# A change to a kernel

A Trainium2 kernel in raw Bass. Each change is traced through the code before it is run; then its result is given, and at the end why.

## The inputs

From the reference program:

~~~python
D_MODEL = 1024
BATCH = 1
SEQ = 256
DEPTH = 1
RET_WIDTH = D_MODEL
RET_HEADS = 8
RET_HEAD_DIM = RET_WIDTH // RET_HEADS
RET_CHUNK = 128
ROPE_BASE = 10000.0
LRU_WIDTH = D_MODEL
LRU_BLOCKS = 8
LRU_BLOCK_DIM = LRU_WIDTH // LRU_BLOCKS
LRU_C = 8.0
CONV_WIDTH = 4
MIX_WIDTH = RET_WIDTH + LRU_WIDTH
IN_SPLITS = (RET_WIDTH, 2 * RET_WIDTH, 3 * RET_WIDTH, 4 * RET_WIDTH, 4 * RET_WIDTH + LRU_WIDTH)
IN_WIDTH = 4 * RET_WIDTH + 2 * LRU_WIDTH
NORM_EPS = 1e-6
DEPTH_2 = 2
CTX_LEN = 256
GRID_W = 64
N_BRANCH = 3
BRANCH_W = D_MODEL // 2
HEAD_DIM = 64
ML_HEADS = 4
ML_HEAD_DIM = BRANCH_W // ML_HEADS
ML_CHUNK = 64
GQA_HEADS = BRANCH_W // HEAD_DIM
GQA_KV_HEADS = 2
GQA_GROUP = GQA_HEADS // GQA_KV_HEADS
NA_HEADS = BRANCH_W // HEAD_DIM
NA_WIN_R = 8
NA_WIN_C = 16
Q_BLOCK = 128
ROPE_THETA = 10000.0
FFN_DIM = ((8 * D_MODEL // 3 + 127) // 128) * 128
CONV_K = 3
EPS = 1e-6
IN_SPLITS_2 = tuple(sum(IN_SIZES[:i + 1]) for i in range(len(IN_SIZES) - 1))
def setup_inputs(seed=0):
    out = dict(first_inputs(seed))
    for name, value in second_inputs(seed + 1).items():
        if name != "x":
            out[name + "_2"] = value
    return out
def setup_inputs(seed=0):
    import zlib
    import numpy as np
    out = dict(_drawn_inputs(seed))
    spreads = {}
    factors = {'conv_b': 2.829,
     'gate_a_b': 34.225,
     'gate_x_b': 23.445,
     'g_post_ffn_2': 2.762,
     'g_ml_out_2': 3.097,
     'g_q_2': 8.0,
     'g_k_2': 8.0,
     'na_rpb_2': 25.557,
     'conv_b_2': 5.458}
    for name, (base, spread) in spreads.items():
        noise = np.random.default_rng([zlib.crc32(name.encode()), seed]).standard_normal(out[name].shape)
        drawn = base * np.exp(spread * noise) if base else spread * noise
        out[name] = jnp.asarray(drawn.astype(out[name].dtype))
    for name, factor in factors.items():
        out[name] = (out[name] * factor).astype(out[name].dtype)
    return out
~~~

## The kernel

This version passes the check below. Parts that the changes do not touch are left out, as marked.

~~~python
from contextlib import ExitStack
import numpy as np
import concourse.bass as bass
from concourse import mybir
F32 = mybir.dt.float32
F32R = mybir.dt.float32r
ACT = mybir.ActivationFunctionType
ALU = mybir.AluOpType
AX = mybir.AxisListType
P = 128
D = 1024
KD = D // P
T = 256
NT = T // P
TT = 2 * T
COLS = 512
KP = 2
RING = 4
# ... lines 19 to 23 left out
FIRST_MODS, APART = 16, 6
EARLY_MODS = FIRST_MODS + APART
BOTH_MODS = 2 * KD
EPS = 1e-6
HEADS = 8
MH = 4
AH = 8
# ... lines 31 to 33 left out
FB = FF // P
GRID = 64
WIN = 16
LAYERS = 2
# ... lines 38 to 72 left out
def stream():
# ... lines 74 to 77 left out
    for l in range(LAYERS):
        out += chunk("w_in_2", l, 0, 9)
        out += chunk("w_in_2", l, 9, 11) + chunk("w_branch", l, 0, 2, BW // P)
        for b in (1, 2):
            for half in range(2):
                out += chunk("w_in_2", l, 9 + 2 * b + half, 10 + 2 * b + half)
                out += chunk("w_branch", l, 2 * b + half, 2 * b + half + 1, BW // P)
        out += chunk("w_out_2", l, 0, 2)
        out += chunk("w_up", l, 0, FB // 2)
        out += chunk("w_down", l, 0, 2, FB)
    return out
def piece(name, l, c):
    return stream().index((name, l, c, 0))
# ... lines 91 to 97 stand in the diff
FIRST_UP = stream().index(("w_up", 0, 0, 0))
def mod_after():
    at = [5, 6, 7, 9, 12, 15, 18, 21, 24, 27, 30, 34, 37, 40, 42, 44]
# ... lines 101 to 120 left out
    before = (EARLY_MODS - slot + EARLY_SLOTS - 1) // EARLY_SLOTS
    return slot, before + n // MOD_SLOTS + 1, j - MOD_SLOTS if n >= MOD_SLOTS else slot + EARLY_SLOTS * (before - 1)
def build(nc, wst, mods_in, c_in, x_in, ctx_in, vec_in, tab_in, rot_in, decay_in, gatew_in, rowg_in, gout_in, bias_in, out, plan,
# ... lines 124 to 127 left out
    def sb(name, shape, at, dt=F32):
        return nc.alloc_sbuf_tensor_at(name, shape, dt, offset=base + int(at))
    resid = [sb("resid_c", [P, NT, D], 0), sb("resid_x", [P, NT, D], 8 * KB)]
# ... lines 131 to 133 left out
    w_hi = sb("w_hi", [P, RING, KP, COLS], 64 * KB, F32R)
    w_lo = sb("w_lo", [P, RING, KP, COLS], 80 * KB, F32R)
    R = 96 * KB
    C = R + 88.0625 * KB
    decay = sb("decay", [P, HEADS, T], 0)
    xT_hi = sb("xT_hi", [P, KD, T], 16 * KB, F32R)
    xT_lo = sb("xT_lo", [P, KD, T], 24 * KB, F32R)
# ... lines 141 to 149 left out
    sg = sb("sg", [P, NT, D], R + 56 * KB)
    glT = sb("glT", [P, HEADS, T], R + 73 * KB)
    rot = sb("rot", [P, 2, T], R + 81 * KB)
    rot_tmp = sb("rot_tmp", [P, 2, T], R + 83 * KB)
    sT = sb("sT", [P, 2, 3 * P], R + 85 * KB)
    xn1 = sb("xn1", [P, NT, D], R + 32 * KB)
# ... lines 156 to 158 left out
    S = R
# ... lines 160 to 193 left out
    at = [C]
# ... lines 195 to 202 left out
    modT = small("modT", [P, LAYERS, 48, 2])
# ... lines 204 to 209 left out
    gcol = small("gcol", [P, KD, 2])
    zero = small("zero", [P, 1])
    ss = small("ss", [P, 64])
    rs = small("rs", [P, 64])
    att = small("att", [P, 4, 4])
    eps = small("eps", [P, 1])
# ... lines 216 to 263 left out
    def shared(l, which):
        return l == 0 and which == "ffn"
    def halved(l, which):
        return l > 0 or which == "ffn"
    def ntmp_pair(l, which, gi, p):
        w = len(groups(l, which)[gi]) * P
        tmp = ntmp_low if l and which == "mix" else ptmp
        return tmp[:, p, 0:2 * w].rearrange("p (k t) -> p k t", k=2)
# ... lines 272 to 277 stand in the diff
        half = slice(h % 2 * HD, h % 2 * HD + HD)
        if kind == "ga":
            return (gqT_lo if lo else gqT_hi)[half, h // 2, cols]
        return nqT_lo[h // 2][half, cols] if lo else nqT_hi[half, h // 2, cols]
    def k_of(kind, lo, h, n):
        half = slice(h % 2 * HD, h % 2 * HD + HD)
# ... lines 284 to 335 left out
    bank = [es.enter_context(nc.psum_tensor(f"bank{b}", [P, 512], F32)) for b in range(8)]
# ... lines 337 to 339 left out
    hi_ready = es.enter_context(nc.semaphore("hi_ready"))
    lo_ready = es.enter_context(nc.semaphore("lo_ready"))
    piece_used = es.enter_context(nc.semaphore("piece_used"))
# ... lines 343 to 350 left out
    ctx_loaded = es.enter_context(nc.semaphore("ctx_loaded"))
# ... lines 352 to 357 left out
    gain_stored = es.enter_context(nc.semaphore("gain_stored"))
    gain_loaded = es.enter_context(nc.semaphore("gain_loaded"))
    class Counter:
        def __init__(self, name):
            self.name, self.sem, self.n = name, es.enter_context(nc.semaphore(name)), 0
        def next(self, key):
            self.n += 1
            plan[(self.name, key)] = (self.name, self.n)
            return self.sem, 1
        def at(self, key):
            assert planning or (self.name, key) in plan, (self.name, key)
            name, n = plan.get((self.name, key), (self.name, 1))
            return by_name[name], n
# ... lines 371 to 437 left out
    root_ready = Counter("root_ready")
    rows_ready = Counter("rows_ready")
# ... lines 440 to 445 stand in the diff
    right_ready = Counter("right_ready")
    yT_hi_ready = Counter("yT_hi_ready")
    yT_ready = Counter("yT_ready")
    gcol_ready = Counter("gcol_ready")
    stat_ready = Counter("stat_ready")
    zo_ready = Counter("zo_ready")
    eps_ready = Counter("eps_ready")
    signals = (acol_ready, blank_ready, gates_clear, gates_ready, ak_raw, ak_ready, aq_ready, bias_used, conv_done, conv_mid, conv_ready, exp_done,
               fT_hi_ready, fT_ready, ffn_prod, ffn_silu, floor_ready, gate_used, h1_ready, h1_squares, h1_sum, u1_ready, u1_squares, u1_sum, hT_hi_ready, hT_ready,
               hT_tmp_ready, k_ready, lam_ready, lam_scaled, log_ready, lru_a, lru_clamped, lru_e2, lru_gated, lru_hi,
# ... lines 456 to 462 stand in the diff
    turn = {"rot": 0, "acc": 0, "gemm": 0, "side": 0, "ret": 0, "score": 0, "turned": 0, "out": 0}
    pools = {"rot": [0, 1, 2, 3, 4, 5], "acc": [6, 7], "gemm": [0, 1, 2, 3], "side": [4, 5], "ret": [4, 5, 6, 7],
             "score": [4, 5], "turned": [6], "out": [7]}
    fills = [0] * 8
    pieces = [0]
    def take(pe, key, pool="rot"):
        b = pools[pool][turn[pool] % len(pools[pool])]
        turn[pool] += 1
        if uses[b]:
            pe.wait_ge(bank_drained[b], uses[b])
        uses[b] += 1
        plan[("bank", key)] = b, uses[b]
        return bank[b]
# ... lines 476 to 479 left out
    def filled(key):
        b = plan[("bank", key)][0]
        fills[b] += 1
        plan[("filled", key)] = ("bank", b, fills[b], pieces[0])
        return bank_filled[b], 1
    def psum(key):
        return bank[plan.get(("bank", key), (0, 1))[0]]
# ... lines 487 to 489 left out
    def drained_at(key):
        b, n = plan.get(("bank", key), (0, 1))
        return bank_drained[b], n
    def ffn_lag(l):
        last = l == LAYERS - 1
# ... lines 495 to 509 left out
        def next(self):
            return self.tell(self.chain, self.chain.n)
        def tell(self, counter, key):
            inc = counter.next(key)
            self.at = counter.name, counter.n
            return inc
# ... lines 516 to 519 left out
        def last(self):
            return by_name[self.at[0]], self.at[1]
        def mark(self, counter, key):
            plan[(counter.name, key)] = self.at
    A, W = Steps("act_chain"), Steps("dve_chain")
    with nc.Block() as block:
        @block.sync
        def _(sp):
            sp.dma_start(resid[1][:, 1, :], x_in[:, 1, :]).then_inc(x_loaded[1], 16)
            sp.dma_start(tab[:, 0:P], tab_in[:, 0:P]).then_inc(ident_loaded, 16)
            sp.dma_start(vec[:], vec_in).then_inc(vec_loaded, 16)
            def store_gain(l, which):
# ... lines 532 to 541 stand in the diff
                dst = gain_mix if which == "mix" else gain_ffn
                for c in range(2 if l == 0 else 1):
                    row = gain_rows[gain_index(l, which), c, :, :].rearrange("k p -> (k p)").unsqueeze(0)
# ... lines 545 to 553 stand in the diff
            for p in range(NPIECES):
                s = p % RING
                if p >= RING:
                    sp.wait_ge(lo_ready, p - RING + 1)
                sp.dma_start(w_raw[:, s, :], wst[p]).then_inc(raw_loaded[s], 16)
                if p in store_at:
                    store_gain(*store_at[p])
                if p in load_at:
                    load_gain(*load_at[p])
                if p == RING:
                    sp.dma_start(c_rows[:], c_in).then_inc(c_loaded, 16)
                if p == RING + 2:
                    sp.dma_start(rot[:], rot_in).then_inc(rot_loaded, 16)
                    sp.dma_start(tab[:, P:NTAB], tab_in[:, P:NTAB]).then_inc(tab_loaded, 16)
                if p == 2 * RING - 1:
                    sp.dma_start(gatew[:], gatew_in).then_inc(gatew_loaded, 16)
# ... lines 570 to 579 left out
        def _(pe):
            def gemm(banks, tiles, x_hi, x_lo, weights_stationary, beside=None, inputs=None,
# ... lines 582 to 589 left out
                for some, of in order:
                    for p in some:
# ... lines 592 to 598 left out
                        for key, subs in of:
# ... lines 600 to 614 left out
                            elif p == n - 1 and closes:
                                mm.then_inc(*filled(key))
                                b, count = plan[("filled", key)][1:3]
# ... lines 618 to 622 left out
            def blocks_T(key, n, x, xs):
                nt = xs.stop - xs.start
                per = 512 // nt
                return [((key, g), [(slice(j * nt, (j + 1) * nt), slice((g * per + j) * P, (g * per + j + 1) * P), xs)
                                    for j in range(per)]) for g in range(n // per)]
            def gemm_T(key, xs, x_hi, x_lo, n=4, tiles=KD, **more):
                gemm(blocks_T(key, n, None, xs), tiles, x_hi, x_lo, True, **more)
            def gemm_tok(key, tts, x_hi, x_lo, tiles=KD, cols=COLS, at=0, **more):
                per = 512 // cols
                banks = []
                for g in range(len(tts) // per):
                    banks.append(((key, g), [(slice(j * cols, (j + 1) * cols), slice(at, at + cols),
                                              slice(tts[g * per + j] * P, (tts[g * per + j] + 1) * P)) for j in range(per)]))
                gemm(banks, tiles, x_hi, x_lo, False, **more)
            pe.wait_ge(*blank_ready.at(0))
            for _ in range(WARM):
                pe.matmul(psum(("xT", 0))[:, 0:P], onrm[:, 0, 0:P], onrm[:, 0, 0:P], start=True, stop=True)
# ... lines 640 to 645 stand in the diff
                        mm = pe.transpose(ps[:, j * T + t * P:j * T + (t + 1) * P],
# ... lines 647 to 652 stand in the diff
                ps = take(pe, ("gate", n), "acc")
                pe.matmul(ps[:, 0:T], gatew[:, 0, n, :], xc[:, n, :], start=True, stop=True)
                mm = pe.matmul(ps[:, T:2 * T], gatew[:, 1, n, :], xc[:, n, :], start=True, stop=True)
                mm.then_inc(*filled(("gate", n)))
# ... lines 657 to 660 left out
            def ret_scores(h):
# ... lines 662 to 666 left out
                mm.then_inc(*filled(("rs", h)))
            def ret_out(h):
                pe.wait_ge(*drained_at(("rs", h)))
# ... lines 670 to 681 left out
            def norm_T(l, which, gi, pool="rot"):
# ... lines 683 to 686 left out
                for p in range(KD // 2):
                    if p % 2 == 0 and by_rows(l, which):
                        for t in of:
                            pe.wait_ge(*(right_ready if p else left_ready).at((l, which, t)))
# ... lines 691 to 700 left out
                    mm.then_inc(*filled(("nT", l, which, gi, p)))
                if gi and which == "ffn" and l != LAYERS - 1:
                    turn["rot"] -= KD // 2
            def gemm_by_groups(banks, l, which):
                at = pieces[0]
                n = KD // KP
# ... lines 707 to 713 stand in the diff
                        if gi == 0 and p == (n - 1 if shared(l, which) or late else n // 2):
                            norm_T(l, which, 1)
                        if gi == 0:
                            pieces[0] = at + p + 1
                            pe.wait_ge(hi_ready, at + p + 1)
                        pe.wait_ge(*hT_hi_ready.at((l, which, gi, p)))
                        turns = [(t, banks) for t in range(3)]
                        if shared(l, which) and p == 0:
                            turns = [(t, [bank_]) for bank_ in banks for t in range(3)]
                        for n_turn, (t, some) in enumerate(turns):
                            w, x = passes[t]
                            if n_turn < 3 and gi == 0 and w is w_lo:
                                pe.wait_ge(lo_ready, at + p + 1)
                            if n_turn < 3 and x is hT_lo:
                                pe.wait_ge(*hT_ready.at((l, which, gi, p)))
                            for key, pool_, subs, stationary in some:
# ... lines 730 to 751 left out
                                elif done:
                                    mm.then_inc(*filled(key))
                                    if gi == 0:
                                        b_, count = plan[("filled", key)][1:3]
# ... lines 756 to 792 left out
            def out_last():
                at = pieces[0]
                for t in range(NT):
                    for c in range(2):
                        key = (("out", c), t)
                        for p in range(2):
                            n = at + 2 * c + p
                            pieces[0] = max(pieces[0], n + 1)
                            if t == 0:
                                pe.wait_ge(hi_ready, n + 1)
                                pe.wait_ge(lo_ready, n + 1)
                                pe.wait_ge(*drained_at(("ry", 5 + KP * p)))
# ... lines 805 to 809 left out
                            if t == NT - 1:
                                mm.then_inc(piece_used, 1)
                        if t == NT - 1:
                            plan[("filled", key)] = ("piece", 0, at + 2 * (c + 1), at + 2 * (c + 1))
                        else:
                            mm.then_inc(*filled(key))
                            b, count = plan[("filled", key)][1:3]
# ... lines 817 to 823 stand in the diff
            gemm_T(("in", 3), xs, xT_hi, xT_lo, beside=first_gates)
            first_gates.finish()
            gemm_tok(("in", 4), [0, 1], xT_hi, xT_lo, beside=last_gates)
            last_gates.finish()
            gemm_tok(("in", 5), [0, 1], xT_hi, xT_lo, beside=early)
            for c in (6, 7, 8, 9):
                gemm_T(("in", c), xs, xT_hi, xT_lo, beside=early)
# ... lines 831 to 833 left out
            for c in range(2):
                gemm_tok(("out", c), [0, 1], mix_hi, mix_lo, beside=late, first_k=KD, closes=False,
                         inputs=None if c else lambda p: lru_y.at(KP * p + KP - 1))
            late.finish()
            for c in range(2):
                if c == 1:
                    norm_T(0, "mix", 0, "ret")
                gemm_tok(("out", c), [0, 1], mix_hi, mix_lo, tiles=4, opens=False, closes=False,
                         inputs=None if c else lambda p: drained_at(("ry", KP * p + KP - 1)))
            out_last()
            for l in range(LAYERS):
# ... lines 845 to 877 left out
                def attention(kind, v_, prob):
# ... lines 879 to 883 left out
                    def a_scores(h, t):
                        n, cols = keys(t), slice(t * P, (t + 1) * P)
# ... lines 886 to 931 left out
                gemm_by_groups(first, l, "mix")
# ... lines 933 to 1007 left out
                def merge(b, beside=None):
# ... lines 1009 to 1012 left out
                    for half in range(2):
                        if b:
                            gemm_T(("zg", l, b, half), qs, hT_hi, hT_lo, beside=beside)
                        if half == 0:
                            pe.wait_ge(*yT_ready.at((l, b)))
                        gemm_T(("br", l, b, half), qs, yT_hi, yT_lo, tiles=BW // P, beside=beside)
                def turn_mlstm():
                    pe.wait_ge(*ml_y.at(l))
                    for h in range(MH):
                        ps = take(pe, ("my", l, h), "ret")
                        for t in q_tts:
                            mm = pe.transpose(ps[:, t * P:(t + 1) * P], ptmp[:, t, h * P:(h + 1) * P], ident)
                        mm.then_inc(*filled(("my", l, h)))
                na = Beside(attention("na", nv, nprob), NA_EVERY[l], NA_SKIP[l])
# ... lines 1027 to 1032 stand in the diff
                             within=None if last or c == 0 else lambda: norm_T(0, "ffn", 0),
                             inputs=None if c else lambda p, l=l: merged_ready.at((l, KP * p + KP - 1)))
                if last:
                    norm_T(l, "ffn", 0)
                def turn_up():
                    for t in q_tts:
                        pe.wait_ge(*drained_at((("upt", l), t)))
                    for g in range(2):
# ... lines 1041 to 1045 left out
                        mm.then_inc(*filled((("up", l, 0), g)))
# ... lines 1047 to 1057 left out
                for c in range(2):
                    gemm_tok(("down", l, c), q_tts, fT_hi, fT_lo, tiles=FB, by_bank=c == 1,
                             inputs=None if c else lambda p, l=l: fT_ready.at((l, p)))
        hi_done = [0]
        @block.scalar
        def _(act):
            a = nc.scalar
            def split_hi(upto):
                while hi_done[0] < min(upto, NPIECES):
                    p = hi_done[0]
                    act.wait_ge(raw_loaded[p % RING], 16 * (p // RING + 1))
                    if p >= RING:
                        act.wait_ge(piece_used, p - RING + 1)
                    used = slice(0, USED_COLS[p])
                    a.activation(w_hi[:, p % RING, :, used], w_raw[:, p % RING, :].rearrange("p (k n) -> p k n", k=KP)[:, :, used],
                                 ACT.Copy).then_inc(hi_ready, 1)
                    hi_done[0] += 1
            def ahead(key):
                split_hi(plan.get(("filled", key), (0, 0, 0, 0))[3] + RING - 1)
            act.dma_start(resid[1][:, 0, :], x_in[:, 0, :]).then_inc(x_loaded[0], 16)
            act.wait_ge(*eps_ready.at(0))
            a.activation(rs[:, 60:61], eps[:], ACT.Sqrt).then_inc(*A.next())
            act.wait_ge(x_loaded[0], 16)
            a.activation(xn1[:, 0, :], resid[1][:, 0, :], ACT.Square, accum_out=ss[:, 0:1]).then_inc(*A.next())
# ... lines 1082 to 1087 stand in the diff
                act.wait_ge(*filled_at(("xT", g)))
                ps = psum(("xT", g))
                for j in range(2):
                    k = 2 * g + j
                    a.activation(xT_hi[:, k, :], ps[:, j * T:(j + 1) * T], ACT.Copy, scale=V("norm_in_g", k))\
                        .then_inc(*(A.tell(xT_hi_ready, g) if j else A.next()))
            a.activation(lam[:, 0, :], V("lambda", 0, HEADS), ACT.Abs).then_inc(*A.next())
            act.wait_ge(*A.last())
# ... lines 1096 to 1102 stand in the diff
                for g in range(2):
                    key = (("in", c), g)
                    ahead(key)
                    act.wait_ge(*filled_at(key))
                    for j in range(2):
                        n = 4 * c + 2 * g + j
                        a.activation(xc[:, n, :], psum(key)[:, j * T:(j + 1) * T], ACT.Identity, scale=V("conv_w", 24 + n),
                                     bias=V("conv_b", n)).then_inc(*(A.tell(taps_begun, n // 2) if j else A.next()))
            def lru_gate(n):
# ... lines 1112 to 1114 left out
                a.activation(lru_r[:, n, :], psum(key)[:, 0:T], ACT.Sigmoid, bias=V("gate_a_b", n)).then_inc(*A.next())
                a.activation(lru_i[:, n, :], psum(key)[:, T:2 * T], ACT.Sigmoid, bias=V("gate_x_b", n)).then_inc(*A.drain(key))
# ... lines 1117 to 1204 left out
            for n in range(4, HEADS):
# ... lines 1206 to 1209 left out
            ret_sqrt(5, False)
            split_hi(51)
# ... lines 1212 to 1233 stand in the diff
                a.activation(rows_of(l, which, t)[:, 0:COLS], rows_from(l, which, t)[:, 0:COLS], ACT.Copy, scale=ss[:, 4 + t:5 + t])\
                    .then_inc(*A.tell(left_ready, (l, which, t)))
            def norm_root(l, which, t, junk):
                act.wait_ge(*resid_ready.at((l, which, t)))
                a.activation(junk, resid[t // 2][:, t % 2, :], ACT.Square, accum_out=ss[:, 56 + t:57 + t]).then_inc(*A.next())
                act.wait_ge(*A.last())
                a.activation(rs[:, 56 + t:57 + t], ss[:, 56 + t:57 + t], ACT.Sqrt, scale=1.0 / D, bias=eps[:])\
                    .then_inc(*A.tell(root_ready, (l, which, t)))
            def norm_hi(l, which, gi, p):
                act.wait_ge(*hT_tmp_ready.at((l, which, gi, p)))
                if halved(l, which):
# ... lines 1245 to 1247 left out
                    a.activation(ntmp_pair(l, which, gi, p)[:, 0, :], psum(key)[:, 0:len(of) * P], ACT.Identity,
                                 scale=scol[:, 2 * p, s:s + 1], bias=modT[:, l, 8 * o + 2 * p, s:s + 1]).then_inc(*A.drain(key))
                    act.wait_ge(*A.last())
                a.activation(normed_pair(hT_hi, l, which, gi, p), ntmp_pair(l, which, gi, p), ACT.Copy)\
# ... lines 1252 to 1257 stand in the diff
            norm_hi(0, "mix", 0, 1)
            split_hi(LAST_OUT + 4)
            for p in (2, 3):
                norm_hi(0, "mix", 0, p)
            def out_squares(t, c):
                cols = slice(c * COLS, (c + 1) * COLS)
# ... lines 1264 to 1294 left out
            def output(l, which, w, tts, nxt):
                for c in range(2):
                    for g, t in enumerate(tts):
# ... lines 1298 to 1319 left out
                        if c:
                            act.wait_ge(*post_ms.at((l, which, t)))
                            act.wait_ge(*stat_ready.at((l, which, t)))
                            a.activation(rs[:, 4 + t:5 + t], ss[:, 9 + 2 * t:10 + 2 * t], ACT.Sqrt, scale=1.0 / D,
                                         bias=ss[:, 24 + t:25 + t]).then_inc(*A.tell(post_root, (l, which, t)))
# ... lines 1325 to 1356 left out
            for l in range(LAYERS):
# ... lines 1358 to 1593 left out
                for c in range(FB // 2 + lag):
                    if c < FB // 2:
                        for g in range(4 // per):
# ... lines 1597 to 1601 left out
                            for j in range(per):
                                q = g * per + j
                                blk = 2 * c + q % 2 + (FB if q >= 2 else 0)
                                a.activation(conv[:, q, conv_cols(c)], psum(key)[:, j * nq:(j + 1) * nq], ACT.Identity,
                                             scale=V(f"ffn_w{l}", 2 * FB + blk), bias=V(f"ffn_b{l}", blk))\
# ... lines 1607 to 1621 left out
        def _(dve):
            v = nc.vector
            lo_done = [0]
            def split_lo(upto):
                while lo_done[0] < min(upto, NPIECES):
                    p = lo_done[0]
                    dve.wait_ge(hi_ready, p + 1)
                    used = slice(0, USED_COLS[p])
                    v.tensor_tensor(w_lo[:, p % RING, :, used], w_raw[:, p % RING, :].rearrange("p (k n) -> p k n", k=KP)[:, :, used],
                                    w_hi[:, p % RING, :, used].bitcast(F32), ALU.subtract).then_inc(lo_ready, 1)
                    lo_done[0] += 1
            def ahead(key, more=0):
                split_lo(plan.get(("filled", key), (0, 0, 0, 0))[3] + RING - 1 + more)
# ... lines 1635 to 1637 left out
            v.memset(eps[:], EPS).then_inc(*W.tell(eps_ready, 0))
            dve.wait_ge(x_loaded[1], 16)
# ... lines 1640 to 1654 stand in the diff
                    k = 2 * g + j
                    v.scalar_tensor_tensor(xT_lo[:, k, :], ps[:, j * T:(j + 1) * T], V("norm_in_g", k),
# ... lines 1657 to 1662 stand in the diff
            dve.wait_ge(*W.last())
            v.tensor_tensor(lam[:, 2, :], lam[:, 2, :], lam[:, 3, :], ALU.add).then_inc(*W.next())
# ... lines 1665 to 1668 left out
            def modulations():
                for i, (m, sets) in enumerate(mod_jobs()):
                    l, j = divmod(m, MOD_BLOCKS)
                    split_lo(after[i] - 1)
                    slot, count, _ = mod_place(i)
                    dve.wait_ge(mod_loaded[slot], 16 * count)
                    if i:
                        dve.wait_ge(mod_used, i)
                    for s in sets:
                        w = mod_slot[slot]
                        product = w if s == sets[-1] else junk_of_mod(m)
                        mm = v.scalar_tensor_tensor(product, w, 1.0, c_rows[:, s, :], ALU.mult, ALU.mult,
                                                    accum_out=modT[:, l, j, s:s + 1])
# ... lines 1682 to 1684 left out
            def mod_ops(n):
                for _ in range(n):
                    next(mods, None)
            def mod_bias(l, j0, j1, sets, done):
                dve.wait_ge(mod_used, done)
                b = V(f"b_mod{l}", j0, j1 - j0).unsqueeze(2).to_broadcast([P, j1 - j0, sets])
                v.tensor_tensor(modT[:, l, j0:j1, 0:sets], modT[:, l, j0:j1, 0:sets], b, ALU.add).then_inc(*W.next())
# ... lines 1692 to 1762 left out
            def ret_lo(h):
                ahead(("ry", h))
                dve.wait_ge(*ret_hi.at(h))
                v.tensor_tensor(mix_lo[:, h, :], psum(("ry", h))[:, 0:T], mix_hi[:, h, :].bitcast(F32), ALU.subtract)\
                    .then_inc(*W.drain(("ry", h)))
# ... lines 1768 to 1770 left out
            def lru_input(n):
                ahead(("gate", n))
                dve.wait_ge(*drained_at(("gate", n)))
                v.tensor_tensor(lru_i[:, n, :], lru_i[:, n, :], xc[:, n, :], ALU.mult).then_inc(*W.tell(lru_ix, n))
            def lru_gating(n):
                ahead((("in", 6 + n // 4), n % 4 // 2))
                dve.wait_ge(*drained_at((("in", 6 + n // 4), n % 4 // 2)))
                v.tensor_tensor(xc[:, n, :], xc[:, n, :], glT[:, n, :], ALU.mult).then_inc(*W.tell(lru_gated, n))
            def lru_lo(n):
                dve.wait_ge(*lru_hi.at(n))
                v.tensor_tensor(mix_lo[:, HEADS + n, :], xc[:, n, :], mix_hi[:, HEADS + n, :].bitcast(F32), ALU.subtract)\
# ... lines 1782 to 1784 left out
            def lru_scan(n):
                dve.wait_ge(*W.last())
# ... lines 1787 to 1792 stand in the diff
            for i in range(2):
                conv_pair(i)
                split_lo(8 + i)
            mod_ops(2)
# ... lines 1797 to 1921 left out
            ret_lo(5)
            mod_ops(1)
            split_lo(56)
# ... lines 1925 to 1933 stand in the diff
                dve.wait_ge(*W.last())
                n = 2 if l == 0 or which == "mix" else 1
                v.tensor_scalar(scol[:, :, 0:n], modT[:, l, 8 * (o + 1):8 * (o + 2), 0:n], 1.0, None, ALU.add).then_inc(*W.next())
                dve.wait_ge(*W.last())
                v.tensor_tensor(scol[:, :, 0:n], scol[:, :, 0:n], pre.unsqueeze(2).to_broadcast([P, KD, n]), ALU.mult)\
                    .then_inc(*W.next())
            def post_gains(l, which):
# ... lines 1941 to 1948 stand in the diff
                v.reciprocal(ss[:, 4 + t:5 + t], rs[:, 56 + t:57 + t])\
                    .then_inc(*(W.tell(inv_ready, (l, which, t)) if by_rows(l, which) else W.next()))
                dve.wait_ge(*W.last())
                if not by_rows(l, which):
                    v.tensor_scalar(diag[:, t, :], ident, ss[:, 4 + t:5 + t], None, ALU.mult)\
                        .then_inc(*W.tell(diag_ready, (l, which, t)))
                    return
                v.tensor_scalar(rows_of(l, which, t)[:, COLS:D], rows_from(l, which, t)[:, COLS:D], ss[:, 4 + t:5 + t], None, ALU.mult)\
                    .then_inc(*W.tell(right_ready, (l, which, t)))
# ... lines 1958 to 1982 left out
            def norm_second(l, which):
                for p in range(KD // 2):
                    norm_tmp(l, which, 1, p)
# ... lines 1986 to 1996 stand in the diff
                norm_lo(0, "mix", 0, p)
            split_lo(LAST_OUT + 3)
            norm_tmp(0, "mix", 0, 2)
            split_lo(LAST_OUT + 4)
# ... lines 2001 to 2003 left out
            def out_sum(t, c):
                key, cols = (("out", c), t), slice(c * COLS, (c + 1) * COLS)
# ... lines 2006 to 2045 left out
            for t in range(NT):
                split_lo(LAST_OUT + 9 + t)
                resid_rows(t)
            def post(l, which, w, tts, gains, nxt):
                split_lo(piece("w_out_2" if which == "mix" else "w_down", l, 1) + RING - 1)
                dve.wait_ge(gain_loaded, 16 * gain_loads(l, which))
                if nxt is not None:
# ... lines 2053 to 2059 stand in the diff
                    o = o_of(which, t)
                    v.tensor_scalar(ss[:, 24 + t:25 + t], ss[:, 8 + 2 * t:9 + 2 * t], 1.0 / D, EPS, ALU.mult, ALU.add)\
                        .then_inc(*W.tell(post_ms, (l, which, t)))
                    v.tensor_tensor(o[:, 0:COLS], o[:, 0:COLS], gains[:, t // 2, 0:COLS], ALU.mult).then_inc(*W.next())
                for g, t in enumerate(tts):
# ... lines 2065 to 2099 left out
                    if nxt is None:
                        for half in range(2):
                            cols = slice(half * COLS, (half + 1) * COLS)
# ... lines 2103 to 2564 left out
    cols = np.asarray(cols)
# ... lines 2566 to 2629 left out
    half = HD // 2
# ... lines 2631 to 2641 left out
    rot = np.stack([np.concatenate([np.cos(ang)] * 2), np.concatenate([-np.sin(ang), np.sin(ang)])], axis=1)
# ... lines 2643 to 2653 left out
    c0 = np.clip(p % GRID - WIN // 2, 0, GRID - WIN)[:, None, None]
# ... lines 2655 to 2660 left out
    tab, rot, decay = shape_tables()
# ... lines 2662 to 2688 left out
    plan = {}
# ... lines 2690 to 2694 left out
~~~

## The check

Each version is built for the chip and then run in the instruction-level simulator with its race detector on. The run must end, and the outputs must be finite and agree with the reference within bounds. A version can fail by a data race, a semaphore race, a deadlock, NaN or inf, wrong values, a read of memory that it has not written, or a refusal by the build. The simulator fills memory that was never written with NaN and refuses most reads of bytes that still belong to an earlier tile.

## Change 1, to the kernel above

~~~diff
--- before.py
+++ after.py
@@ -91,7 +91,7 @@
 NPIECES = len(stream())
 USED_COLS = [KV_COLS if name == "w_in_2" and c == 0 else COLS for name, _, c, _ in stream()]
 FIRST_MERGE = stream().index(("w_in_2", 0, 9, 0))
-WARM = 24
+WARM = 22
 LAST_OUT = stream().index(("w_out", 0, 0, KD // 2))
 FIRST_GA = stream().index(("w_in_2", 0, 3, 0))
 FIRST_DOWN = stream().index(("w_down", 0, 0, 0))
@@ -272,6 +272,8 @@
     gain_rows = nc.dram_tensor("gain_rows", (2 * LAYERS, 2, KD, P), F32, kind="Internal").ap()
     def gain_index(l, which):
         return 2 * l + (which == "ffn")
+    def gain_column(l, which):
+        return 1 if l and which == "ffn" else 0
     def gain_loads(l, which):
         return sum(2 if i < 2 else 1 for i in range(gain_index(l, which) + 1))
     def q_of(kind, lo, h, cols):
@@ -440,6 +442,8 @@
     xT_hi_ready = Counter("xT_hi_ready")
     xT_ready = Counter("xT_ready")
     xn_ready = Counter("xn_ready")
+    xn_inv = Counter("xn_inv")
+    xn_left = Counter("xn_left")
     diag_ready = Counter("diag_ready")
     inv_ready = Counter("inv_ready")
     left_ready = Counter("left_ready")
@@ -456,7 +460,7 @@
                lru_ix, lru_mult, lru_y, merged_hi, merged_ready, merged_sum, ml_e, ml_exp, ml_root, ml_ss, ml_w_ready,
                ml_y, mv_ready, c_ready, neg_max, post_ms, post_root, probT_used, qk_hi, square_ready, scaled, swapped, taps_begun, q_ready,
                qk_root, qk_ss, resid_ready, ret_hi, ret_root, ret_var, ret_y, root_ready, rows_ready, xT_hi_ready,
-               xT_ready, xn_ready, diag_ready, inv_ready, left_ready, right_ready, yT_hi_ready, yT_ready, gcol_ready, stat_ready, zo_ready, eps_ready)
+               xT_ready, xn_ready, xn_inv, xn_left, diag_ready, inv_ready, left_ready, right_ready, yT_hi_ready, yT_ready, gcol_ready, stat_ready, zo_ready, eps_ready)
     by_name = {c.name: c.sem for c in signals}
     by_name.update({f"bank_drained{b}": bank_drained[b] for b in range(8)})
     uses = [0] * 8
@@ -532,10 +536,10 @@
                 n = 2 if l == 0 else 1
                 sp.wait_ge(*gcol_ready.at((l, which)))
                 for c in range(n):
-                    sp.dma_start(gain_rows[gain_index(l, which), c, :, :].rearrange("k p -> p k"), gcol[:, :, c], allow_slow_non_contiguous=True)\
+                    sp.dma_start(gain_rows[gain_index(l, which), c, :, :].rearrange("k p -> p k"), gcol[:, :, gain_column(l, which) + c], allow_slow_non_contiguous=True)\
                         .then_inc(gain_stored, 16)
             def load_gain(l, which):
-                sp.wait_ge(gain_stored, 16 * gain_loads(l, which))
+                sp.wait_ge(gain_stored, 16 * gain_loads(l, "ffn" if l else which))
                 if l == 0 and which == "mix":
                     sp.wait_ge(mod_used, APART + 48)
                 sp.wait_ge(*(yT_ready.at((l, 1)) if which == "mix" else fT_ready.at((l, FB // 2 - 1))))
@@ -545,9 +549,9 @@
                     sp.dma_start(dst[:, 1 - c, :], row.to_broadcast([P, D])).then_inc(gain_loaded, 16)
             store_at, load_at = {}, {}
             for l in range(LAYERS):
-                store_at[piece("w_in_2", l, 9)] = l, "mix"
+                store_at[piece("w_in_2", l, 4 if l else 9)] = l, "mix"
                 load_at[piece("w_out_2", 0, 0) + 4 if l == 0 else piece("w_in_2", l, 13) + 4] = l, "mix"
-                store_at[piece("w_up", l, 4)] = l, "ffn"
+                store_at[piece("w_in_2", l, 5) if l else piece("w_up", l, 4)] = l, "ffn"
                 load_at[piece("w_down", l, 0) + 5] = l, "ffn"
             after, jobs = mod_after(), mod_jobs()
             m = 0
@@ -640,6 +644,8 @@
             pe.wait_ge(ident_loaded, 16)
             for g in range(KD // 2):
                 pe.wait_ge(*xn_ready.at(("b1", g // 2)))
+                if g == 0:
+                    pe.wait_ge(*xn_left.at(0))
                 ps = take(pe, ("xT", g))
                 for j in range(2):
                     for t in range(NT):
@@ -647,6 +653,32 @@
                                           xn1[:, t, (2 * g + j) * P:(2 * g + j + 1) * P], ident)
                 mm.then_inc(*filled(("xT", g)))
             xs = slice(0, T)
+            def gemm_first(banks):
+                at, n = pieces[0], KD // KP
+                for p in range(n):
+                    s = (at + p) % RING
+                    pieces[0] = at + p + 1
+                    pe.wait_ge(hi_ready, at + p + 1)
+                    pe.wait_ge(*xT_hi_ready.at(p))
+                    for t, (w, x) in enumerate(((w_hi, xT_hi), (w_hi, xT_lo), (w_lo, xT_hi))):
+                        if t == 1:
+                            pe.wait_ge(*xT_ready.at(p))
+                        if t == 2:
+                            pe.wait_ge(lo_ready, at + p + 1)
+                        for key, subs in banks:
+                            ps = psum(key) if p or t else take(pe, key)
+                            for i, (oc, wc, xcols) in enumerate(subs):
+                                for kk in range(KP):
+                                    k = p * KP + kk
+                                    mm = pe.matmul(ps[:, oc], w[:, s, kk, wc], x[:, k, xcols], start=(k == 0 and t == 0 and i == 0),
+                                                   stop=(k == KD - 1 and t == 2), skip_group_check=True)
+                            if t == 2 and key == banks[-1][0]:
+                                mm.then_inc(piece_used, 1)
+                                plan[("filled", key)] = ("piece", 0, at + n, at + n)
+                            elif t == 2 and p == n - 1:
+                                mm.then_inc(*filled(key))
+                                b, count = plan[("filled", key)][1:3]
+                                plan[("filled", key)] = ("bank", b, count, at + n)
             def gate(n):
                 pe.wait_ge(*conv_ready.at(n))
                 pe.wait_ge(gatew_loaded, 16)
@@ -707,7 +739,7 @@
                 late = l == 0 and which == "mix"
                 held, last_key = {}, banks[-1][0]
                 whole, rest_x, rest_w = (w_hi, hT_hi), (w_hi, hT_lo), (w_lo, hT_hi)
-                passes = (whole, rest_x, rest_w) if l and which == "ffn" else (whole, rest_w, rest_x)
+                passes = (whole, rest_w, rest_x) if (l, which) in ((0, "ffn"), (1, "mix")) else (whole, rest_x, rest_w)
                 for gi, of in enumerate(groups(l, which)):
                     a, b = of[0] * P, (of[-1] + 1) * P
                     for p in range(n):
@@ -817,7 +849,7 @@
                             plan[("filled", key)] = ("bank", b, count, at + 1)
             early = Beside(retention_early(), RET_EVERY, EARLY_SKIP)
             late = Beside(retention_late(), RET_EVERY // 2, 2 * RET_SKIP)
-            gemm_T(("in", 0), xs, xT_hi, xT_lo, inputs=xT_ready.at)
+            gemm_first(blocks_T(("in", 0), 4, None, xs))
             gemm_T(("in", 1), xs, xT_hi, xT_lo)
             gemm_T(("in", 2), xs, xT_hi, xT_lo)
             first_gates, last_gates = Beside(gates(0, 4), GATE_EVERY), Beside(gates(4, HEADS), GATE_EVERY)
@@ -1027,6 +1059,7 @@
                 merge(0, na)
                 merge(1, na)
                 na.finish()
+                turn["rot"] = 4
                 merge(2)
                 for c in range(2):
                     gemm_tok(("wo", l, c), q_tts, mg_hi, mg_lo, by_bank=c == 1,
@@ -1082,6 +1115,8 @@
             act.wait_ge(*A.last())
             act.wait_ge(*square_ready.at(0))
             a.activation(rs[:, 0:2], ss[:, 0:2], ACT.Sqrt, scale=1.0 / D, bias=eps[:]).then_inc(*A.tell(root_ready, "b1"))
+            act.wait_ge(*xn_inv.at(0))
+            a.activation(xn1[:, 1, 0:COLS], resid[1][:, 1, 0:COLS], ACT.Copy, scale=rs[:, 3:4]).then_inc(*A.tell(xn_left, 0))
             act.wait_ge(vec_loaded, 16)
             for g in range(KD // 2):
                 split_hi(g + 1)
@@ -1096,7 +1131,7 @@
             a.activation(lam[:, 1, :], lam[:, 0, :], ACT.Exp, scale=-1.0).then_inc(*A.next())
             act.wait_ge(*A.last())
             a.activation(lam[:, 2, :], lam[:, 1, :], ACT.Ln, bias=1.0).then_inc(*A.tell(lam_ready, 0))
-            split_hi(RING + 1)
+            split_hi(RING + 2)
             act.wait_ge(c_loaded, 16)
             a.activation(c_rows[:], c_rows[:], ACT.Silu).then_inc(*A.tell(c_ready, 0))
             def lru_in(c):
@@ -1212,22 +1247,21 @@
             tok(11, sg, ACT.Silu)
             split_hi(53)
             ret_sqrt(6, False)
+            act.wait_ge(*drained_at(("rs", HEADS - 1)))
+            act.dma_start(resid[0][:], ctx_in).then_inc(ctx_loaded, 16)
             ret_mix(4)
             split_hi(55)
             ret_mix(5)
             ret_sqrt(7, False)
-            act.wait_ge(*drained_at(("rs", HEADS - 1)))
-            act.dma_start(resid[0][:], ctx_in).then_inc(ctx_loaded, 16)
+            act.wait_ge(ctx_loaded, 16)
+            for t in range(NT):
+                a.activation(xn1[:, t, :], resid[0][:, t, :], ACT.Square, accum_out=ss[:, 56 + t:57 + t]).then_inc(*A.next())
+                act.wait_ge(*A.last())
+                a.activation(rs[:, 56 + t:57 + t], ss[:, 56 + t:57 + t], ACT.Sqrt, scale=1.0 / D, bias=eps[:])\
+                    .then_inc(*A.tell(root_ready, (0, "mix", t)))
             split_hi(56)
             ret_mix(6)
             ret_mix(7)
-            split_hi(LAST_OUT)
-            act.wait_ge(ctx_loaded, 16)
-            for t in range(NT):
-                a.activation(sg[:, t, :], resid[0][:, t, :], ACT.Square, accum_out=ss[:, 56 + t:57 + t]).then_inc(*A.next())
-                act.wait_ge(*A.last())
-                a.activation(rs[:, 56 + t:57 + t], ss[:, 56 + t:57 + t], ACT.Sqrt, scale=1.0 / D, bias=eps[:])\
-                    .then_inc(*A.tell(root_ready, (0, "mix", t)))
             def norm_left(l, which, t):
                 act.wait_ge(*A.last())
                 act.wait_ge(*inv_ready.at((l, which, t)))
@@ -1252,6 +1286,7 @@
                     .then_inc(*A.tell(hT_hi_ready, (l, which, gi, p)))
             for t in range(NT):
                 norm_left(0, "mix", t)
+            split_hi(LAST_OUT)
             split_hi(LAST_OUT + 2)
             norm_hi(0, "mix", 0, 0)
             split_hi(LAST_OUT + 3)
@@ -1640,15 +1675,13 @@
             v.scalar_tensor_tensor(xn1[:, 1, :], resid[1][:, 1, :], 1.0, resid[1][:, 1, :], ALU.mult, ALU.mult,
                                    accum_out=ss[:, 1:2]).then_inc(*W.tell(square_ready, 0))
             dve.wait_ge(*root_ready.at("b1"))
-            v.reciprocal(rs[:, 2:4], rs[:, 0:2]).then_inc(*W.next())
+            v.reciprocal(rs[:, 2:4], rs[:, 0:2]).then_inc(*W.tell(xn_inv, 0))
             dve.wait_ge(*W.last())
-            for half in range(2):
+            for half, t in ((0, 0), (1, 0), (1, 1)):
                 cols = slice(half * COLS, (half + 1) * COLS)
-                for t in range(NT):
-                    v.tensor_scalar(xn1[:, t, cols], resid[1][:, t, cols], rs[:, 2 + t:3 + t], None, ALU.mult)\
-                        .then_inc(*(W.tell(xn_ready, ("b1", half)) if t == NT - 1 else W.next()))
+                v.tensor_scalar(xn1[:, t, cols], resid[1][:, t, cols], rs[:, 2 + t:3 + t], None, ALU.mult)\
+                    .then_inc(*(W.tell(xn_ready, ("b1", half)) if t == half else W.next()))
             for g in range(KD // 2):
-                split_lo(g + 1)
                 dve.wait_ge(*xT_hi_ready.at(g))
                 ps = psum(("xT", g))
                 for j in range(2):
@@ -1657,6 +1690,7 @@
                                            xT_hi[:, k, :].bitcast(F32), ALU.mult, ALU.subtract)\
                         .then_inc(*(W.drain(("xT", g)) if j else W.next()))
                 W.mark(xT_ready, g)
+                split_lo(g + 1)
             split_lo(RING)
             dve.wait_ge(*lam_ready.at(0))
             v.tensor_scalar(lam[:, 3, :], V("lambda", 0, HEADS), -1.0, 0.0, ALU.mult, ALU.max).then_inc(*W.next())
@@ -1787,6 +1821,7 @@
                 dve.wait_ge(*lru_a.at(n))
                 v.tensor_tensor_scan(xc[:, n, :], lru_r[:, n, :], lru_i[:, n, :], 0.0, ALU.mult, ALU.add).then_inc(*W.next())
             split_lo(RING + 1)
+            split_lo(RING + 2)
             dve.wait_ge(*c_ready.at(0))
             mod_ops(2)
             split_lo(6)
@@ -1925,9 +1960,6 @@
             mod_ops(2)
             ret_lo(6)
             mod_ops(1)
-            ret_lo(7)
-            mod_ops(1)
-            mod_bias(0, 0, 16, 2, EARLY_MODS)
             def norm_gains(l, which):
                 o = 0 if which == "mix" else 3
                 pre = V(f"g_pre_{which}{l}", 0, KD)
@@ -1941,8 +1973,8 @@
                 o = 0 if which == "mix" else 3
                 dve.wait_ge(*W.last())
                 g_post = V(f"g_post_{which}{l}", 0, KD)
-                n = 2 if l == 0 else 1
-                v.tensor_tensor(gcol[:, :, 0:n], modT[:, l, 8 * (o + 2):8 * (o + 3), 0:n],
+                n, c0 = 2 if l == 0 else 1, gain_column(l, which)
+                v.tensor_tensor(gcol[:, :, c0:c0 + n], modT[:, l, 8 * (o + 2):8 * (o + 3), 0:n],
                                 g_post.unsqueeze(2).to_broadcast([P, KD, n]), ALU.mult).then_inc(*W.tell(gcol_ready, (l, which)))
             def norm_right(l, which, t):
                 dve.wait_ge(*root_ready.at((l, which, t)))
@@ -1986,11 +2018,15 @@
                     if p:
                         norm_lo(l, which, 1, p - 1)
                 norm_lo(l, which, 1, KD // 2 - 1)
+            for t in range(NT):
+                norm_right(0, "mix", t)
+            ret_lo(7)
+            mod_ops(1)
+            mod_bias(0, 0, 16, 2, EARLY_MODS)
             v.memset(acol[:], 0.0).then_inc(*W.tell(gates_clear, 0))
             norm_gains(0, "mix")
-            for t in range(NT):
-                norm_right(0, "mix", t)
             split_lo(LAST_OUT)
+            dve.wait_ge(*W.last())
             for p in range(2):
                 norm_tmp(0, "mix", 0, p)
                 split_lo(LAST_OUT + 1 + p)
@@ -2053,7 +2089,10 @@
                     if which == "ffn":
                         v.memset(acol[:], 0.0).then_inc(*W.tell(gates_clear, l + 1))
                     norm_gains(*nxt)
-                    post_gains(*nxt)
+                    if nxt != (1, "ffn"):
+                        post_gains(*nxt)
+                    if nxt == (1, "mix"):
+                        post_gains(1, "ffn")
                 for g, t in enumerate(tts):
                     ahead(((w, l, 0), g), g > 0 and which == "mix")
                     dve.wait_ge(*drained_at(((w, l, 0), g)))
~~~

### Trace

1. The hunks in order.
   - `WARM` goes from 24 to 22.
   - `gain_column` gives layer 1 "ffn" column 1 of `gcol`.
   - Counters `xn_inv` and `xn_left` are created and listed in `signals`.
   - `store_gain` reads the new column, and `load_gain` waits for more stores in layer 1.
   - The layer 1 stores move to pieces ("w_in_2", 1, 4) and (…, 5).
   - PE waits on `xn_left`.
   - `gemm_first` replaces `gemm_T(("in", 0))`.
   - The `passes` order changes.
   - `turn["rot"] = 4` is set before `merge(2)`.
   - ACT writes `xn1[:, 1, 0:COLS]`.
   - ACT splits to RING + 2.
   - The context load and its squares move up, with junk `xn1` instead of `sg`; `split_hi(LAST_OUT)` moves after `norm_left`.
   - DVE loses one scaling, moves `split_lo(g + 1)`, adds `split_lo(RING + 2)`, and moves `norm_right` before `ret_lo(7)`.
   - `post_gains` writes by column and is called for (1, "ffn") early.

2. `WARM`: 22 matmuls on the bank of ("xT", 0), whose result nobody needs. The first transpose follows on the same engine. Nothing counts them.

3. First norm, ACT part. Are `rs[:, 3:4]`, `resid[1][:, 1]` and the target free? `xn_inv` comes from the reciprocal that writes `rs[:, 2:4]`. The target was DVE's square product. ACT has already passed `act.wait_ge(*square_ready.at(0))`, which also carries DVE's `x_loaded[1]` wait. ACT reaches the `xn_inv` wait after issuing the root that DVE needs, so no cycle forms. A Copy with a [P,1] scale is legal.

4. First norm, DVE part. The trips are (0,0), (1,0), (1,1). `t == half` tells ("b1",0) on the first and ("b1",1) on the third. PE at g=0 and g=1 needs columns 0:512 of both t: t=0 by `xn_ready`, t=1 by `xn_left`. g=1 inherits both waits; g=2 waits for ("b1",1), behind (1,0) in DVE's strict FIFO. All four quarters are written once.

5. `gemm_first`, banks and flags. `blocks_T` with nt=256 gives per=2 and two banks, taken at p=0, t=0. After the four xT banks 0..3 they are banks 4 and 5. Start is set only at k=0, t=0, i=0. For i=1 the columns are 256:512, whose bits that start cleared, so the first write overwrites and kk=1 adds. The Trainium skill's PSUM page describes exactly this: `first_mm` clears the whole bank's bits, and a later group in disjoint columns overwrites. The second bank has its own start. Each k gets hi·hi, hi·lo and lo·hi once.

6. `gemm_first`, waits. p=0: `hi_ready` 1, `xT_hi_ready.at(0)`, then `xT_ready.at(0)` before reading `xT_lo`, then `lo_ready` 1 before `w_lo`. p=3 waits for 4 of each. Does `W.mark(xT_ready, g)` still name the drain with `split_lo` moved? The mark is made before the split, and the split's increments do not touch `W.at`. `piece_used` rises once per p, on the last matmul of the last bank, giving 1..4. That bank's fill is ("piece", 0, 4, 4), the form `out_last` uses; the other gets `filled` at p=3 only. TensorE matmuls complete in order, so one increment covers both banks.

7. Ring at the start. `split_hi(RING + 2)` converts pieces 4 and 5, needing `piece_used` 1 and 2. Those need `lo_ready` 1 and 2, given in the DVE loop at g=0 and g=1 before DVE waits for `lam_ready`, which ACT told before this split. SP loads piece 5 after `lo_ready` 2. DVE's `split_lo(RING + 2)` needs `hi_ready` 6, available before ACT's `c_loaded` wait. No cycle.

8. `passes`. Only (0, "mix") changes: `hT_lo` comes before `w_lo`. The waits are attached to the operand (`w is w_lo`, `x is hT_lo`), so they move too. DVE runs `norm_lo(0, "mix", 0, 0)` before it splits beyond `LAST_OUT + 4`, so the new order fits. The stop and piece lines are left out.

9. `turn["rot"] = 4`. Every `take` waits for `bank_drained[b]` at its tracked use, so a new rotation cannot overlap bytes. Could it wait for a drain that comes later on the consumer? `na.finish()` has issued all attention work, and that must be drained to make the yT that `merge(2)` needs. Later rot offsets shift together.

10. Gains. Stores number 2, 2, 1, 1, so `gain_loads(1, "ffn")` is 6 and the layer 1 loads wait for 96, every store there is. With both stores in flight 80 would have been ambiguous; the changed wait removes that. `gcol` reuse: in `post(0, "ffn")` DVE first waits for `gain_loaded`, whose loads waited for 64 stored, so the old columns have been read. The two new writes go to columns 0 and 1. SP's stores at chunks 4 and 5 block only on `post(0, "ffn")`, whose gains precede its fills; SP is then already past w_down. `post_gains(1, "ffn")` needs `modT[:, 1, 40:48]` with its bias. The line adding it is left out; the printed code neither shows nor denies it.

11. Context load earlier. `resid[0]` covers bytes 0..8K, the same as `decay` (8·256·4 = 8K). The wait on ("rs", 7) drained moves with it. Does that drain need ACT's `ret_mix(4)`? `ret_sqrt(6, False)` precedes it, but the retention order is left out. `ret_out` waits for its score drain first, and no printed line makes score 7 wait on `ret_mix(4)`.

12. Junk `xn1` occupies R+32K to R+40K, while `sg`, at R+56K, remains readable for the last heads. The other tenants of that range are left out, as is `rows_of`. No printed buffer (glT R+73K, rot R+81K, sT R+85K) meets it.

13. Order of DVE and ACT at the join. `norm_right` waits for `root_ready`, told before ACT's `ret_mix(6)`; DVE has just passed `ret_hi(6)`. ACT's `norm_left` waits for `inv_ready`, which DVE gives without `ret_lo(7)`. `split_hi(LAST_OUT)` now lies behind that. DVE needs 56 from the printed `split_lo(56)`, which ACT gives earlier. `ahead(("ry", 6))` may ask for a few more. ACT's matching call in `ret_mix` is left out, so this is the deadlock risk.

14. Removed neighbour. `norm_right` used to stand between `norm_gains` and `norm_tmp`, and its waits ordered the `scol` write. The VectorE page of the Trainium skill warns that a scalar operand read right after its write is stale without a semaphore. The new `dve.wait_ge(*W.last())` after `split_lo(LAST_OUT)` names the last `norm_gains` write and closes it.

15. Weighing. No printed line gives a certain fault. The riskiest new access is PE's early read of `xT_hi`, `xT_lo` and `w_lo` in `gemm_first`, closed by `xT_hi_ready.at(p)`, `xT_ready.at(p)` and `lo_ready, at + p + 1`. What remains uncertain is the aliasing of `xn1`, the layer 1 bias and the split counts at the join. The forecast is a pass, with a race on `xn1` or a deadlock next in likelihood.

Verdict before the run: it passes the check (chance of passing: 77 in 100).

### Result

The version passed the check. It also gave the right result on a Trainium2 chip.

## Why change 1 passed

A near version failed with a data race:

~~~text
RaceCondition: Single-core race (core 0)
READ(scol_120) without proper synchronization with prior op WRITE(scol_120) which is DVE instruction #298, but this READ is only synchronized with DVE instructions through #297.
Prior Instruction I-15536 : DVE TensorTensor wait:S[dve_chain]>=116 out=[dt.float32@scol_120_set:[[16, 128], [1, 16]]] in=[dt.float32@scol_120_set:[[16, 128], [1, 16]], dt.float32@vec_112_set+120:[[596, 128], [1, 8], [0, 2]]] op=AluOpType.mult  update:S[dve_chain]++1
[cut]
~~~

From that version to this one:

~~~diff
--- before.py
+++ after.py
@@ -740,5 +740,5 @@
                 held, last_key = {}, banks[-1][0]
                 whole, rest_x, rest_w = (w_hi, hT_hi), (w_hi, hT_lo), (w_lo, hT_hi)
-                passes = (whole, rest_w, rest_x) if l != (which == "ffn") else (whole, rest_x, rest_w)
+                passes = (whole, rest_w, rest_x) if (l, which) in ((0, "ffn"), (1, "mix")) else (whole, rest_x, rest_w)
                 for gi, of in enumerate(groups(l, which)):
                     a, b = of[0] * P, (of[-1] + 1) * P
@@ -2027,4 +2027,5 @@
             norm_gains(0, "mix")
             split_lo(LAST_OUT)
+            dve.wait_ge(*W.last())
             for p in range(2):
                 norm_tmp(0, "mix", 0, p)
~~~

The easiest place to break was the DVE join before the first layer's `norm_tmp`. The passing kernel ran `norm_gains(0, "mix")`, whose last operation multiplies `scol`, and then `norm_right`. Its `dve.wait_ge(*W.last())` after the reciprocal also covered that multiply. The change moves `norm_right` ahead of `ret_lo(7)`, so this cover is gone. The new `dve.wait_ge(*W.last())` after `split_lo(LAST_OUT)` replaces it. `split_lo` increments only `lo_ready`, so `W.last()` still names the `scol` multiply.

The near version lacked that line. Its message gives the write as DVE #298, a TensorTensor `mult` on `scol`, with the read synchronized only through #297. The reader's own instruction is cut. It is likely in `norm_tmp(0, "mix", 0, p)`, the first call after `split_lo(LAST_OUT)`, though its body is left out. The message shows the rule that a read needs a wait or an explicit drain that covers the write. That this holds on the same engine too follows from the repair, a DVE wait on DVE's own chain, and from the VectorE page named in step 14.

The other differing line, the `passes` condition, is inert: both forms put `rest_w` second for (0, "ffn") and (1, "mix"), and `rest_x` second for the other two.

In `gemm_first`, each operand has its own wait: `hi_ready`, `xT_hi_ready.at(p)`, `xT_ready.at(p)` and `lo_ready`. The layer 1 loads wait for 96, all six stores.

The trace in hindsight. The forecast was right. Step 14 decided it: it listed the waits lost with `norm_right` and closed them with the new wait, the line the near version lacks. Step 15 ranked `gemm_first` as riskiest; the near run shows `scol` was a real one.

Step 6 is false in "p=3 waits for 4 of each": that holds for `hi_ready`, `lo_ready` and `xT_hi_ready`, but `W.mark(xT_ready, g)` follows `W.drain`, so `xT_ready.at(3)` should be the first drain of bank 3, count 1 (the body of `drain` is left out).

Steps 8, 10, 11, 12 and 13 rested partly on left-out lines. The pass settles for the simulator the layer 1 bias, the aliasing of `xn1`, the score drain and the split counts. The chip result is reported separately and was right.

To carry over. When a block is moved away on one engine's queue, list the waits inside it and check that the write before its old place is still covered before the read after it, as with `scol` between `norm_gains` and `norm_tmp`.
